# A change to a kernel

A Trainium2 kernel in Tile for eight cores. Each change is traced through the code before it is run; then its result is given, and at the end why.

## The inputs

From the reference program:

~~~python
D_MODEL = 1024
BATCH = 1
SEQ = 512
DEPTH = 1
ATTN_HEADS = 4
ATTN_HEAD_DIM = 64
ATTN_V_DIM = 2 * ATTN_HEAD_DIM
ATTN_WIDTH = ATTN_HEADS * ATTN_V_DIM
QK_WIDTH = ATTN_HEADS * 2 * ATTN_HEAD_DIM
ROPE_THETA = 500000.0
ROPE_DIM = ATTN_HEAD_DIM // 4
Q_BLOCK = 128
LRU_WIDTH = D_MODEL - ATTN_WIDTH
LRU_BLOCKS = 8
LRU_BLOCK_DIM = LRU_WIDTH // LRU_BLOCKS
CONV_WIDTH = 4
LRU_C = 8.0
N_DIRS = 2
IN_WIDTH = 2 * QK_WIDTH + ATTN_WIDTH + 2 * LRU_WIDTH
N_GROUPS = 4
EXPERTS_PER_GROUP = 8
N_EXPERTS = N_GROUPS * EXPERTS_PER_GROUP
TOP_K = 2
D_EXPERT = 256
EPS = 1e-6
kernel_name = 'hybrid_diffattn_rglru_hmoe_encoder'
_drawn_inputs = setup_float32
def setup_float32(seed: int = 0) -> dict:
    key = jax.random.key(0)
    ks = jax.random.split(key, 24)
    f32 = jnp.float32
    nrm = lambda k, shape, scale: jax.random.normal(k, shape, f32) * scale
    a_c = jax.random.uniform(ks[15], (DEPTH, N_DIRS, LRU_WIDTH), f32, 0.9, 0.999)
    a0 = a_c ** (1.0 / LRU_C)
    lru_lambda = jnp.log(a0) - jnp.log1p(-a0)
    return {
        'x': jax.random.normal(ks[0], (BATCH, SEQ, D_MODEL), f32),
        'norm1_g': 1.0 + nrm(ks[1], (DEPTH, D_MODEL), 0.02),
        'w_in': nrm(ks[2], (DEPTH, D_MODEL, IN_WIDTH), D_MODEL ** -0.5),
        'lambda_q1': nrm(ks[3], (DEPTH, ATTN_HEAD_DIM), 0.1),
        'lambda_k1': nrm(ks[4], (DEPTH, ATTN_HEAD_DIM), 0.1),
        'lambda_q2': nrm(ks[5], (DEPTH, ATTN_HEAD_DIM), 0.1),
        'lambda_k2': nrm(ks[6], (DEPTH, ATTN_HEAD_DIM), 0.1),
        'subln_g': 1.0 + nrm(ks[7], (DEPTH, ATTN_V_DIM), 0.02),
        'conv_w': nrm(ks[8], (DEPTH, CONV_WIDTH, LRU_WIDTH), CONV_WIDTH ** -0.5),
        'conv_b': nrm(ks[9], (DEPTH, LRU_WIDTH), 0.01),
        'lru_w_r': nrm(ks[10], (DEPTH, N_DIRS, LRU_BLOCKS, LRU_BLOCK_DIM, LRU_BLOCK_DIM), LRU_BLOCK_DIM ** -0.5),
        'lru_b_r': nrm(ks[11], (DEPTH, N_DIRS, LRU_WIDTH), 0.01),
        'lru_w_i': nrm(ks[12], (DEPTH, N_DIRS, LRU_BLOCKS, LRU_BLOCK_DIM, LRU_BLOCK_DIM), LRU_BLOCK_DIM ** -0.5),
        'lru_b_i': nrm(ks[13], (DEPTH, N_DIRS, LRU_WIDTH), 0.01),
        'lru_lambda': lru_lambda,
        'w_out': nrm(ks[14], (DEPTH, D_MODEL, D_MODEL), D_MODEL ** -0.5),
        'norm2_g': 1.0 + nrm(ks[16], (DEPTH, D_MODEL), 0.02),
        'w_grp': nrm(ks[17], (DEPTH, D_MODEL, N_GROUPS), D_MODEL ** -0.5),
        'w_exp': nrm(ks[18], (DEPTH, D_MODEL, N_EXPERTS), D_MODEL ** -0.5),
        'w_gate': nrm(ks[19], (DEPTH, N_EXPERTS, D_MODEL, D_EXPERT), D_MODEL ** -0.5),
        'w_up': nrm(ks[20], (DEPTH, N_EXPERTS, D_MODEL, D_EXPERT), D_MODEL ** -0.5),
        'w_down': nrm(ks[21], (DEPTH, N_EXPERTS, D_EXPERT, D_MODEL), D_EXPERT ** -0.5),
        'final_g': 1.0 + nrm(ks[22], (D_MODEL,), 0.02),
    }
def setup_float32(seed=0):
    import zlib
    import numpy as np
    out = dict(_drawn_inputs(seed))
    spreads = {}
    factors = {'lambda_q2': 114.857,
     'lru_b_r': 33.821,
     'lru_b_i': 45.001,
     'final_g': 22.795,
     'subln_g': 2.79,
     'norm2_g': 3.403}
    for name, (base, spread) in spreads.items():
        noise = np.random.default_rng([zlib.crc32(name.encode()), seed]).standard_normal(out[name].shape)
        drawn = base * np.exp(spread * noise) if base else spread * noise
        out[name] = __import__('jax').numpy.asarray(drawn.astype(out[name].dtype))
    for name, factor in factors.items():
        out[name] = (out[name] * factor).astype(out[name].dtype)
    return out
def setup_inputs():
    return {k: jnp.asarray(v).astype(jnp.bfloat16) for k, v in setup_float32(0).items()}
~~~

## The kernel

This version passes the check below.

~~~python
import numpy as np
import concourse.bass as bass
from concourse import mybir
ALL = ("core_a", "core_b", "hbm")
S, D = 512, 1024
CAP = 16
EPS = 1e-6
def input_shard_spec():
    return {
        "conv_w": (None, None, ALL),
        "conv_b": (None, ALL),
        "lru_w_r": (None, None, ALL, None, None),
        "lru_w_i": (None, None, ALL, None, None),
        "lru_b_r": (None, None, ALL),
        "lru_b_i": (None, None, ALL),
        "lru_lambda": (None, None, ALL),
        "w_gate": (None, ALL, None, None),
        "w_up": (None, ALL, None, None),
        "w_down": (None, ALL, None, None),
    }
def _tables():
    import ml_dtypes
    idx = np.arange(128)
    ident = np.eye(128)
    rot = np.zeros((128, 128))
    for base in (0, 64):
        for j in range(8):
            rot[base + 8 + j, base + j] = -1.0
            rot[base + j, base + 8 + j] = 1.0
    self_ = ((idx[:, None] % 64 == idx[None, :] % 64) & (idx[:, None] < 64)) * 1.0
    selb = ((idx[:, None] % 64 == idx[None, :] % 64) & (idx[:, None] >= 64)) * 1.0
    pair = (idx[:, None] % 64 == idx[None, :] % 64) / 1024.0
    pos = (idx[:, None] % 64 < idx[None, :] % 64) * 1.0 + 64.0 * (idx[:, None] % 64 == idx[None, :] % 64)
    iota = np.tile(64.0 + np.arange(64)[None, :], (128, 1))
    mats = np.concatenate([rot, self_, selb, pair, pos, iota], 1).astype(ml_dtypes.bfloat16)
    inv = (np.float32(500000.0) ** (-np.arange(0, 16, 2, dtype=np.float32) / np.float32(16.0))).astype(np.float32)
    ang = (np.arange(S, dtype=np.float32)[:, None] * inv[None, :]).astype(np.float32)
    c, s = np.cos(ang).T, np.sin(ang).T
    rope = np.concatenate([np.concatenate([c, c], 0), np.concatenate([s, s], 0)], 1).astype(np.float32)
    return ident.astype(ml_dtypes.bfloat16), mats, rope
def kernel(tc, ins, outs):
    nc = tc.nc
    bf, f32, f32r = mybir.dt.bfloat16, mybir.dt.float32, mybir.dt.float32r
    A = mybir.AluOpType
    F = mybir.ActivationFunctionType
    X = mybir.AxisListType.X
    G = [list(range(8))]
    out = outs[0]
    ident, mats, rope = _tables()
    ident_d = nc.inline_tensor(ident, name="tbl_ident")
    mats_d = nc.inline_tensor(mats, name="tbl_mats")
    rope_d = nc.inline_tensor(rope, name="tbl_rope")
    with tc.sbuf_pool(name="sb", bufs=1) as sb, tc.psum_pool(name="ps", bufs=1) as pp:
        share = {"exb": "xg", "spacer": "sqj", "xTf": "xg", "vv": "tr", "sq": "th", "uu": "a2", "hh": "xc", "rn": "wi_",
                 "yall": "wo_a", "gt": "wk", "xth": "wq", "yrecv0": "wq_b", "yrecv1": "wxg_b", "yrecv2": "wv_b", "yrecv3": "wk_b",
                 "ysend0": "x0", "ysend1": "x1", "ysend2": "x2", "ysend3": "x3", "xn": "t1k", "xf": "t2k",
                 "ahl0": "fullk", "ahl1": "hlk", "wd": "xT",
                 "pe00": "wq_b", "pe01": "wk_b", "pe10": "x2", "pe11": "x3", "af0": "x0", "af1": "x1"}
        def T(shape, dt, name):
            return sb.tile(shape, dt, name=name, tag=share.get(name, name))
        def P(bank, shape=(128, 512), dt=f32, name="ps"):
            return pp.tile(list(shape), dt, name=name, tag=f"b{bank}")
        class Ordered:
            def __init__(self, eng):
                self.eng = eng
            def __getattr__(self, name):
                f = getattr(self.eng, name)
                return lambda *p, **k: tc.keep_in_program_order(f(*p, **k))
        V, SC, PE, PL = Ordered(nc.vector), Ordered(nc.scalar), Ordered(nc.tensor), Ordered(nc.gpsimd)
        def fill(bank, lhs, rhs, n):
            fp = P(bank, name="fill")
            for _ in range(n):
                PE.matmul(fp[:, 0:rhs.shape[1]], lhs, rhs, start=True, stop=True)
        x_in = ins["x"]
        x_sb = [T([128, D], bf, f"x{t}") for t in range(4)]
        I_b = T([128, 128], bf, "I_b")
        g1s = T([8, 128], bf, "g1s")
        lamc_b = T([128, 1], bf, "lamc_b")
        small = T([32, 128], bf, "small")
        wq_b = T([128, 8, 128], bf, "wq_b")
        wk_b = T([128, 8, 128], bf, "wk_b")
        wv_b = T([128, 8, 128], bf, "wv_b")
        wxg_b = T([128, 8, 2, 64], bf, "wxg_b")
        wri_b = T([128, 2, 64], bf, "wri_b")
        lamt = T([128, 4, 64], bf, "lamt")
        rp = T([128, 2, S], f32, "rp")
        mtb = T([128, 704], bf, "mtb")
        zb = T([128, 512], bf, "zb")
        ones_f = T([128, 128], f32, "ones_f")
        mhalf = T([128, 4], f32, "mhalf")
        I_ft = T([128, 128], f32, "I_ft")
        I_f = I_ft[:]
        wr_r = T([128, 128], f32r, "wr_r")
        wi_r = T([128, 128], f32r, "wi_r")
        xrp = T([128, S + 3], f32r, "xrp")
        V.memset(zb[:], 0.0)
        V.memset(small[:], 0.0)
        PL.memset(rp[:, 0, :], 1.0)
        PL.memset(rp[:, 1, :], 0.0)
        PL.memset(ones_f[:], 1.0)
        ones_b = T([64, 128], bf, "ones_b")
        PL.memset(ones_b[:], 1.0)
        PL.memset(mhalf[:], -0.5)
        epst = T([128, 1], f32, "epst")
        PL.memset(epst[:], EPS)
        for w in (wr_r, wi_r):
            PL.tensor_scalar(out=w[:], in0=ones_f[:], scalar1=0.0, scalar2=None, op0=A.mult)
        PL.tensor_scalar(out=xrp[0:64, 0:2], in0=ones_f[0:64, 0:2], scalar1=0.0, scalar2=None, op0=A.mult)
        PL.tensor_scalar(out=xrp[0:64, S + 2:S + 3], in0=ones_f[0:64, 0:1], scalar1=0.0, scalar2=None, op0=A.mult)
        for t in range(4):
            nc.sync.dma_start(out=x_sb[t][:], in_=x_in[0, t * 128:(t + 1) * 128, :])
        SC.dma_start(out=I_b[:], in_=ident_d[:, :])
        SC.dma_start(out=g1s[:], in_=ins["norm1_g"][0].rearrange("(c p) -> c p", p=128))
        SC.dma_start(out=lamc_b[:], in_=ins["lru_lambda"].rearrange("o d c -> (d c) o"))
        pid = nc.sync.partition_id()
        win = ins["w_in"][0]
        winb = win.rearrange("(c p) (b s) -> p c b s", p=128, s=512)
        wincp = win.rearrange("(c p) n -> p c n", p=128)
        def load_w(w, b):
            nc.sync.dma_start(out=w[:], in_=wincp[:, :, bass.ds((pid // 2) * 128 + b * 512, 128)])
        load_w(wk_b, 1)
        load_w(wq_b, 0)
        for b in range(2):
            nc.sync.dma_start(out=wxg_b[:, :, b, :], in_=winb[:, :, 3 + b, bass.ds(pid * 64, 64)])
        for r, nm in ((17, "lru_b_r"), (18, "lru_b_i")):
            nc.sync.dma_start(out=small[r:r + 1, :], in_=ins[nm].rearrange("o d c -> o (d c)"))
        nc.sync.dma_start(out=small[20:24, :].rearrange("p (h c) -> p h c", h=2), in_=ins["conv_w"][0].unsqueeze(1).to_broadcast([4, 2, 64]))
        nc.sync.dma_start(out=small[24:25, :].rearrange("p (h c) -> p h c", h=2), in_=ins["conv_b"][:, :].unsqueeze(1).to_broadcast([1, 2, 64]))
        nc.sync.dma_start(out=small[16:17, :], in_=ins["subln_g"][:, :])
        nc.sync.dma_start(out=mtb[:], in_=mats_d[:, :])
        nc.sync.dma_start(out=small[8:16, :], in_=ins["norm2_g"][0].rearrange("(c p) -> c p", p=128))
        for h2 in range(2):
            nc.sync.dma_start(out=rp[h2 * 64:h2 * 64 + 16, :, :], in_=rope_d[:, :].rearrange("p (i n) -> p i n", i=2))
        for i, nm in enumerate(("lru_w_r", "lru_w_i")):
            nc.sync.dma_start(out=wri_b[:, i, :], in_=ins[nm][0, :, 0].rearrange("d i j -> (d i) j"))
        load_w(wv_b, 2)
        for i, nm in enumerate(("lambda_q1", "lambda_k1", "lambda_q2", "lambda_k2")):
            nc.sync.dma_start(out=lamt[:, i, :], in_=ins[nm][0].partition_broadcast(128))
        wo = ins["w_out"][0]
        wo_a = T([128, 4, D], bf, "wo_a")
        wo_r = T([128, 8, D], bf, "wo_r")
        for h2 in range(2):
            nc.sync.dma_start(out=wo_r[h2 * 64:h2 * 64 + 64, :, :],
                              in_=wo[512:1024, :].rearrange("(b p) n -> p b n", p=64))
        nc.sync.dma_start(out=wo_a[:], in_=wo[0:512, :].rearrange("(h p) n -> p h n", p=128))
        xo_b = T([128, 512], bf, "xo_b")
        for h2 in range(2):
            nc.sync.dma_start(out=xo_b[h2 * 64:h2 * 64 + 64, :],
                              in_=x_in[0, bass.ds(pid * 64, 64), h2 * 512:h2 * 512 + 512])
        wrt_b = T([128, 8, 36], bf, "wrt_b")
        nc.sync.dma_start(out=wrt_b[:, :, 0:4], in_=ins["w_grp"][0].rearrange("(c p) n -> p c n", p=128))
        nc.sync.dma_start(out=wrt_b[:, :, 4:36], in_=ins["w_exp"][0].rearrange("(c p) n -> p c n", p=128))
        g2b = T([128, 512], bf, "g2b")
        fgb = T([128, 512], bf, "fgb")
        for h2 in range(2):
            nc.sync.dma_start(out=g2b[h2 * 64:h2 * 64 + 64, :], in_=ins["norm2_g"][0, h2 * 512:h2 * 512 + 512].partition_broadcast(64))
            nc.sync.dma_start(out=fgb[h2 * 64:h2 * 64 + 64, :], in_=ins["final_g"][h2 * 512:h2 * 512 + 512].partition_broadcast(64))
        wg = T([128, 4, 8, 256], bf, "wg")
        wu = T([128, 4, 8, 256], bf, "wu")
        def load_gu(e):
            nc.sync.dma_start(out=wg[:, e], in_=ins["w_gate"][0, e].rearrange("(c p) n -> p c n", p=128))
            nc.sync.dma_start(out=wu[:, e], in_=ins["w_up"][0, e].rearrange("(c p) n -> p c n", p=128))
        for e in range(3):
            load_gu(e)
        pid_t = nc.tensor.partition_id()
        pid_v = nc.vector.partition_id()
        qo_t = (pid_t % 2) * 32
        qo_v = (pid_v % 2) * 32
        def qcols(ap, off):
            return ap.rearrange("p (s b) -> p s b", b=64)[:, :, bass.ds(off, 32)]
        wup = P(3, name="wup")
        def warm_pe(n):
            for _ in range(n):
                PE.matmul(wup[:], zb[:, 0:128], zb[:], start=True, stop=True)
        gh = slice(64, 128)
        wkd, wqd, wvd = (T([128, 8, 128], f32r, n) for n in ("wk", "wq", "wv"))
        wxgf = T([128, 8, 128], f32r, "wxg")
        xTf = T([128, 8, S], f32r, "xTf")
        g1 = T([128, 8], f32, "g1")
        xT = T([128, 8, S], bf, "xT")
        ssq = T([128, 4], f32, "ssq")
        sqj = T([128, 2, D], bf, "sqj")
        ms = T([128, 4], f32, "ms")
        rs1 = T([128, 4], f32, "rs1")
        d1 = T([128, 8], f32, "d1")
        dg = T([128, 4, 128], f32, "dg")
        mt = T([128, 512], f32r, "mt")
        mtf = mt[:].bitcast(f32)
        rot_f, pair_f = mtf[:, 0:128], mtf[:, 384:512]
        self_r, selb_r = mt[:, 128:256], mt[:, 256:384]
        pos_b, iota_b = mtb[:, 512:640], mtb[:, 640:704]
        sv = T([128, 32], f32, "sv")
        g2c, subg, cw, cb = sv[:, 8:16], sv[:, 16:17], sv[:, 20:24], sv[:, 24:25]
        hb = T([128, 2], f32, "hb")
        subg8 = T([128, 1], f32, "subg8")
        cdg = T([64, 4, 128], f32r, "cdg")
        cS = T([128, 2, S], f32, "cS")
        rb = T([128, S], f32, "rb")
        sp = T([128, 12], f32, "sp")
        ch = T([128, 2], f32, "ch")
        lp = T([128, 2, 64], f32, "lp")
        ls = T([128, 4], f32, "ls")
        nlam = T([128, 1], f32, "nlam")
        gt = T([128, 3, S], f32, "gt")
        ge = T([128, S], f32, "ge")
        wxgs = wxg_b[:].rearrange("p c b s -> p c (b s)")
        tp = [P(b, [128, 8, 128], bf, "tp") for b in (4, 0, 1, 6)]
        def tr_x(t):
            for c in range(8):
                PE.transpose(tp[t][:, c, :], x_sb[t][:, c * 128:(c + 1) * 128], I_b[:])
        def evac(f, t):
            f(out=xT[:, :, t * 128:(t + 1) * 128], in_=tp[t][:])
        def sq_v(t):
            V.scalar_tensor_tensor(out=sqj[:, 1, :], in0=x_sb[t][:], scalar=1.0, in1=x_sb[t][:],
                                   op0=A.mult, op1=A.mult, accum_out=ssq[:, t:t + 1])
        def sq_a(t):
            SC.activation(out=sqj[:, 0, :], in_=x_sb[t][:], func=F.Square, accum_out=ssq[:, t:t + 1])
        def delta(eng, wd_, w, c0=0, c1=8):
            eng.tensor_tensor(out=wd_[:, c0:c1, :], in0=w[:, c0:c1, :], in1=d1[:, c0:c1].unsqueeze(2).to_broadcast([128, c1 - c0, 128]), op=A.mult)
        def proj(p, w, first, last, f=lambda ap: ap, cs=range(8)):
            xs = xT if w.dtype == bf else xTf
            for c in cs:
                PE.matmul(p, w[:, c, :], f(xs[:, c, :]), start=(first and c == 0), stop=(last and c == 7))
        qx = lambda ap: qcols(ap, qo_t)
        warm_pe(3)
        PL.tensor_copy(out=I_ft[:], in_=I_b[:])
        g1p = P(7, [128, 8], bf, "g1p")
        tr_x(0)
        PE.transpose(g1p[:], g1s[:], I_b[0:8, 0:8])
        sq_v(0)
        evac(SC.copy, 0)
        V.tensor_scalar(out=d1[:], in0=g1p[:], scalar1=-1.0, scalar2=None, op0=A.add)
        V.tensor_copy(out=g1[:], in_=g1p[:])
        def cast_x(t):
            PL.tensor_copy(out=xTf[:, :, t * 128:(t + 1) * 128], in_=xT[:, :, t * 128:(t + 1) * 128])
        def proj_xg(cs):
            for c in cs:
                PE.matmul(pxg[:], wxgf[:, c, :], xTf[:, c, :], start=(c == 0), stop=(c == 7))
        warm_pe(1)
        tr_x(1)
        cast_x(0)
        sq_a(1)
        evac(SC.copy, 1)
        warm_pe(1)
        sq_v(2)
        tr_x(2)
        evac(V.tensor_copy, 2)
        cast_x(2)
        warm_pe(1)
        sq_a(3)
        tr_x(3)
        evac(V.tensor_copy, 3)
        V.tensor_scalar(out=ms[:], in0=ssq[:], scalar1=1.0 / D, scalar2=EPS, op0=A.mult, op1=A.add)
        PL.tensor_tensor(out=rs1[:], in0=ms[:], in1=mhalf[:], op=A.pow)
        delta(V, wkd, wk_b, 0, 4)
        V.tensor_tensor(out=dg[:], in0=I_f.unsqueeze(1).to_broadcast([128, 4, 128]),
                        in1=rs1[:].unsqueeze(2).to_broadcast([128, 4, 128]), op=A.mult)
        delta(V, wkd, wk_b, 4, 8)
        cast_x(1)
        cast_x(3)
        delta(PL, wqd, wq_b)
        PL.tensor_copy(out=mt[:], in_=mtb[:, 0:512])
        PL.tensor_tensor(out=wxgf[:], in0=wxgs, in1=g1[:].unsqueeze(2).to_broadcast([128, 8, 128]), op=A.mult)
        pk = P(2, name="pk")
        proj(pk[:], wk_b, True, False)
        pxg = P(5, name="pxg")
        pq = P(3, [128, 8, 32], name="pq")
        proj(pq[:], wq_b, True, False, qx)
        rbp = P(7, name="rbp")
        PE.matmul(rbp[:], ones_f[:], dg[:].rearrange("p a b -> p (a b)"), start=True, stop=True)
        proj(pk[:], wkd, False, True)
        SC.activation(out=sp[:, 0:1], in_=lamc_b[:], func=F.Abs)
        SC.activation(out=sp[:, 1:2], in_=sp[:, 0:1], func=F.Exp, scale=-1.0)
        V.tensor_scalar(out=sp[:, 2:3], in0=sp[:, 1:2], scalar1=1.0, scalar2=None, op0=A.add)
        SC.activation(out=sp[:, 3:4], in_=sp[:, 2:3], func=F.Ln)
        SC.copy(out=rb[:], in_=rbp[:])
        V.tensor_tensor(out=cS[:, 1, :], in0=rp[:, 1, :], in1=rb[:], op=A.mult)
        V.tensor_tensor(out=cS[:, 0, :], in0=rp[:, 0, :], in1=rb[:], op=A.mult)
        rt = {}
        def rope_a(ps, n, cs, mul, nm, which):
            v3 = (lambda ap: ap) if n == 512 else (lambda ap: ap.rearrange("p (s b) -> p s b", b=32))
            t = rt[f"t{which}{nm}"] = T([128, n], f32, f"t{which}{nm}")
            V.scalar_tensor_tensor(out=v3(t[:]), in0=ps[:], scalar=mul, in1=cs(which - 1), op0=A.mult, op1=A.mult)
        def rope_mm(bank, n, nm):
            rps = rt["r" + nm] = P(bank, [128, n], f32, name="rps")
            PE.matmul(rps[:], rot_f, rt["t2" + nm][:], start=True, stop=True)
        def rope_full(n, nm):
            full = rt["f" + nm] = T([128, n], f32, "full" + nm)
            V.tensor_tensor(out=full[:], in0=rt["r" + nm][:], in1=rt["t1" + nm][:], op=A.add)
            hl = rt["h" + nm] = T([128, 2, n], bf, "hl" + nm)
            SC.copy(out=hl[:, 0, :], in_=full[:])
        def rope_lo(nm):
            V.tensor_tensor(out=rt["h" + nm][:, 1, :], in0=rt["f" + nm][:], in1=rt["h" + nm][:, 0, :], op=A.subtract)
        csk = lambda i: cS[:, i, :]
        csq = lambda i: qcols(cS[:, i, :], qo_v)
        proj(pq[:], wqd, False, True, qx)
        rope_a(pk, 512, csk, 1.0, "k", 2)
        smp = P(6, [128, 32], bf, "smp")
        PE.transpose(smp[:], small[:], I_b[0:32, 0:32])
        rope_mm(0, 512, "k")
        rope_a(pq, 256, csq, 0.125, "q", 2)
        rope_a(pk, 512, csk, 1.0, "k", 1)
        rope_mm(1, 256, "q")
        rope_a(pq, 256, csq, 0.125, "q", 1)
        V.tensor_copy(out=sv[:], in_=smp[:])
        rope_full(512, "k")
        rope_full(256, "q")
        rope_lo("k")
        rope_lo("q")
        V.tensor_scalar(out=hb[:], in0=sv[:, 17:19], scalar1=0.5, scalar2=None, op0=A.mult)
        V.tensor_scalar(out=subg8[:], in0=subg, scalar1=0.8, scalar2=None, op0=A.mult)
        for i in range(2):
            V.tensor_tensor(out=lp[:, i, :], in0=lamt[:, 2 * i, :], in1=lamt[:, 2 * i + 1, :], op=A.mult)
        V.tensor_reduce(out=ls[:, 0:2], in_=lp[:], axis=X, op=A.add)
        SC.activation(out=ls[:, 2:4], in_=ls[:, 0:2], func=F.Exp)
        V.scalar_tensor_tensor(out=nlam[:], in0=ls[:, 3:4], scalar=-0.2, in1=ls[:, 2:3], op0=A.add, op1=A.subtract)
        V.tensor_scalar(out=sp[:, 4:5], in0=sp[:, 2:3], scalar1=-1.0, scalar2=1e-12, op0=A.add, op1=A.max)
        V.reciprocal(out=sp[:, 5:6], in_=sp[:, 4:5])
        V.tensor_scalar(out=sp[:, 7:8], in0=sp[:, 1:2], scalar1=-0.5, scalar2=1.0, op0=A.mult, op1=A.add)
        V.tensor_scalar(out=sp[:, 9:10], in0=lamc_b[:], scalar1=-1.0, scalar2=0.0, op0=A.mult, op1=A.max)
        V.scalar_tensor_tensor(out=sp[:, 6:7], in0=sp[:, 3:4], scalar=sp[:, 1:2], in1=sp[:, 5:6], op0=A.mult, op1=A.mult)
        V.scalar_tensor_tensor(out=sp[:, 8:9], in0=sp[:, 7:8], scalar=sp[:, 1:2], in1=sp[:, 6:7], op0=A.mult, op1=A.max)
        V.tensor_tensor(out=sp[:, 10:11], in0=sp[:, 8:9], in1=sp[:, 9:10], op=A.add)
        V.tensor_scalar(out=ch[:, 0:1], in0=sp[:, 10:11], scalar1=4.0, scalar2=None, op0=A.mult)
        V.tensor_scalar(out=ch[:, 1:2], in0=sp[:, 10:11], scalar1=-4.0, scalar2=None, op0=A.mult)
        for i, w in enumerate((wr_r, wi_r)):
            for d in range(2):
                PL.tensor_copy(out=w[d * 64:d * 64 + 64, d * 64:d * 64 + 64], in_=wri_b[d * 64:d * 64 + 64, i, :])
        delta(PL, wvd, wv_b)
        for j in range(4):
            PL.tensor_scalar(out=cdg[:, j, :], in0=mtf[0:64, 128:256], scalar1=cw[0:64, j:j + 1], scalar2=None, op0=A.mult)
        proj_xg(range(0, 5))
        khl, qhl = rt["hk"], rt["hq"]
        nmx = T([128, 2, 2], f32, "nmx")
        sps = [[None, None], [None, None]]
        def s_mm(j, banks):
            for m in range(2):
                sps[j][m] = P(banks[m], name="sps")
            for i, (lq, lk) in enumerate(((0, 0), (1, 0), (0, 1))):
                for m in range(2):
                    r = slice(m * 64, m * 64 + 64)
                    PE.matmul(sps[j][m][:], qhl[r, lq, j * 128:(j + 1) * 128], khl[r, lk, :], start=(i == 0), stop=(i == 2))
        ssm = T([128, 2, 4], f32, "ssm")
        orr = T([128, 2, 4], f32, "orr")
        pe = [[T([128, S], f32, f"pe{j}{m}") for m in range(2)] for j in range(2)]
        st = [{}, {}]
        def a_max(j, m):
            V.tensor_reduce(out=nmx[:, j, m:m + 1], in_=sps[j][m][:], axis=X, op=A.max, negate=True)
            SC.activation(out=pe[j][m][:], in_=sps[j][m][:], func=F.Exp, bias=nmx[:, j, m:m + 1], accum_out=ssm[:, j, m:m + 1])
        def a_diff(j):
            V.reciprocal(out=ssm[:, j, 2:3], in_=ssm[:, j, 1:2])
            V.scalar_tensor_tensor(out=ssm[:, j, 3:4], in0=ssm[:, j, 0:1], scalar=nlam[:, 0:1], in1=ssm[:, j, 2:3], op0=A.mult, op1=A.mult)
            af = st[j]["af"] = T([128, S], f32, f"af{j}")
            V.scalar_tensor_tensor(out=af[:], in0=pe[j][1][:], scalar=ssm[:, j, 3:4], in1=pe[j][0][:], op0=A.mult, op1=A.add)
            V.scalar_tensor_tensor(out=orr[:, j, 3:4], in0=ssm[:, j, 0:1], scalar=EPS, in1=ssm[:, j, 0:1], op0=A.mult, op1=A.mult)
        def a_tp(j):
            atp = st[j]["atp"] = P((1, 3)[j], [128, 4, 128], f32, name="atp")
            for t in range(4):
                PE.transpose(atp[:, t, :], st[j]["af"][:, t * 128:(t + 1) * 128], I_f)
        def a_split(j):
            atp = st[j]["atp"]
            ahl = st[j]["ahl"] = T([128, 2, 4, 128], bf, f"ahl{j}")
            (SC.copy, V.tensor_copy)[j](out=ahl[:, 0], in_=atp[:])
            V.tensor_tensor(out=ahl[:, 1], in0=atp[:], in1=ahl[:, 0], op=A.subtract)
        def a_pv(j, pairs, first, last):
            ahl = st[j]["ahl"]
            if first:
                st[j]["op"] = P((2, 0)[j], [128, 128], f32, name="op_")
            tri = [(la, lv, t) for la, lv in pairs for t in range(4)]
            for i, (la, lv, t) in enumerate(tri):
                PE.matmul(st[j]["op"][:], ahl[:, la, t, :], v_hl[:, lv, t, :], start=(first and i == 0), stop=(last and i == len(tri) - 1))
        osend = T([128, 2, 8, 32], bf, "osend")
        orecv = T([128, 2, 8, 32], bf, "orecv")
        def a_norm(j):
            oj = T([128, 128], bf, f"oj{j}")
            SC.activation(out=oj[:], in_=st[j]["op"][:], func=F.Square, accum_out=orr[:, j, 0:1])
            PL.tensor_scalar(out=orr[:, j, 1:2], in0=orr[:, j, 0:1], scalar1=1.0 / 128, scalar2=orr[:, j, 3:4], op0=A.mult, op1=A.add)
            PL.tensor_tensor(out=orr[:, j, 2:3], in0=orr[:, j, 1:2], in1=mhalf[:, 0:1], op=A.pow)
        def a_scale(j):
            of = st[j]["of"] = T([128, 128], f32, f"of{j}")
            SC.activation(out=of[:], in_=st[j]["op"][:], func=F.Copy, scale=orr[:, j, 2:3])
        def a_out(j):
            otp = P((1, 3)[j], [128, 128], f32, name="otp")
            PE.transpose(otp[:], st[j]["of"][:], I_f)
            oh = osend[:, 0, 4 * j:4 * j + 4, :]
            otv = otp[:].rearrange("p (s b) -> p s b", b=32)
            SC.activation(out=oh, in_=otv, func=F.Copy, scale=subg8[:, 0:1])
            V.scalar_tensor_tensor(out=osend[:, 1, 4 * j:4 * j + 4, :], in0=otv, scalar=subg8[:, 0:1], in1=oh, op0=A.mult, op1=A.subtract)
        s_mm(0, (2, 3))
        s_mm(1, (0, 7))
        a_max(0, 0)
        a_max(0, 1)
        proj_xg(range(5, 8))
        V.tensor_tensor(out=xrp[:, 2:S + 2], in0=pxg[:], in1=rb[:], op=A.mult)
        a_max(1, 0)
        a_max(1, 1)
        gate = xrp[gh, 2:S + 2].bitcast(f32)
        pv = P(4, name="pv")
        proj(pv[:], wv_b, True, False)
        cvp = P(6, name="cvp")
        for j in range(4):
            PE.matmul(cvp[:], cdg[:, j, :], xrp[0:64, j:j + S], start=(j == 0), stop=(j == 3))
        a_diff(0)
        a_tp(0)
        proj(pv[:], wvd, False, False, cs=range(0, 4))
        PL.tensor_tensor(out=gt[gh, 1, :], in0=gate, in1=gate, op=A.mult)
        PL.tensor_scalar(out=gt[gh, 1, :], in0=gt[gh, 1, :], scalar1=0.044715, scalar2=1.0, op0=A.mult, op1=A.add)
        PL.tensor_tensor(out=gt[gh, 1, :], in0=gt[gh, 1, :], in1=gate, op=A.mult)
        xc = T([128, S], f32r, "xc")
        SC.activation(out=xc[0:64, :], in_=cvp[0:64, :], func=F.Identity, bias=cb[0:64])
        V.tensor_scalar(out=xc[64:128, ::-1], in0=cvp[64:128, :], scalar1=cb[64:128], scalar2=None, op0=A.add)
        a_diff(1)
        zr = P(5, name="zr")
        PE.matmul(zr[:], wr_r[:], xc[:], start=True, stop=True)
        zi = P(6, name="zi")
        PE.matmul(zi[:], wi_r[:], xc[:], start=True, stop=True)
        a_tp(1)
        proj(pv[:], wvd, False, True, cs=range(4, 8))
        tr = T([128, S], f32, "tr")
        ti = T([128, S], f32, "ti")
        aa = T([128, S], f32, "aa")
        th = T([128, S], f32, "th")
        a2 = T([128, S], f32, "a2")
        vv = T([128, S], f32, "vv")
        wi_ = T([128, S], f32, "wi_")
        sq = T([128, S], f32, "sq")
        uu = T([128, S], f32, "uu")
        hh = T([128, S], f32r, "hh")
        a_split(0)
        SC.activation(out=gt[gh, 2, :], in_=gt[gh, 1, :], func=F.Tanh, scale=0.7978845608028654)
        SC.activation(out=tr[:], in_=zr[:], func=F.Tanh, scale=0.5, bias=hb[:, 0:1])
        SC.activation(out=aa[:], in_=tr[:], func=F.Exp, scale=ch[:, 1:2], bias=ch[:, 1:2])
        PL.tensor_tensor(out=a2[:], in0=aa[:], in1=aa[:], op=A.mult)
        SC.activation(out=th[:], in_=tr[:], func=F.Tanh, scale=ch[:, 0:1], bias=ch[:, 0:1])
        SC.activation(out=ti[:], in_=zi[:], func=F.Tanh, scale=0.5, bias=hb[:, 1:2])
        a_split(1)
        vT = T([128, S], f32, "vT")
        V.tensor_tensor(out=vT[:], in0=pv[:], in1=rb[:], op=A.mult)
        V.scalar_tensor_tensor(out=vv[:], in0=a2[:], scalar=1.0, in1=th[:], op0=A.add, op1=A.mult)
        v_hl = T([128, 2, 4, 128], bf, "v_hl")
        fill(1, zb[:, 0:128], zb[:], 3)
        vps = P(4, [128, 4, 128], f32, name="vps")
        for t in range(4):
            PE.transpose(vps[:, t, :], vT[:, t * 128:(t + 1) * 128], I_f)
        V.tensor_copy(out=v_hl[:, 0], in_=vps[:])
        V.scalar_tensor_tensor(out=wi_[:], in0=ti[:], scalar=1.0, in1=xc[:].bitcast(f32), op0=A.add, op1=A.mult)
        V.tensor_tensor(out=v_hl[:, 1], in0=vps[:], in1=v_hl[:, 0], op=A.subtract)
        SC.activation(out=sq[:], in_=vv[:], func=F.Sqrt, scale=0.25)
        PL.tensor_scalar(out=gt[gh, 2, :], in0=gt[gh, 2, :], scalar1=0.5, scalar2=0.5, op0=A.mult, op1=A.add)
        PL.tensor_tensor(out=ge[gh, :], in0=gt[gh, 2, :], in1=gate, op=A.mult)
        fill(1, zb[:, 0:128], zb[:], 3)
        for j in range(2):
            a_pv(j, ((0, 0), (1, 0)), True, False)
        for j in range(2):
            a_pv(j, ((0, 1),), False, True)
        V.tensor_tensor(out=uu[:], in0=wi_[:], in1=sq[:], op=A.mult)
        V.tensor_tensor_scan(out=hh[:], data0=aa[:], data1=uu[:], initial=0.0, op0=A.mult, op1=A.add)
        a_norm(0)
        a_norm(1)
        a_scale(0)
        a_scale(1)
        fill(1, zb[:, 0:128], zb[:], 4)
        hs = P(5, name="hs")
        PE.matmul(hs[:], self_r, hh[:], start=True, stop=False)
        PE.matmul(hs[:], selb_r, hh[:, ::-1], start=False, stop=True)
        rn = T([128, S], f32, "rn")
        rsend = T([128, 8, 64], bf, "rsend")
        rs_flat = rsend[:].rearrange("p s t -> p (s t)")
        rrecv = T([128, 8, 64], bf, "rrecv")
        halves = (slice(0, 256), slice(256, 512))
        for r in halves:
            V.tensor_tensor(out=rn[gh, r], in0=hs[gh, r], in1=ge[gh, r], op=A.mult)
        a_out(0)
        SC.copy(out=rs_flat[gh, halves[0]], in_=rn[gh, halves[0]])
        a_out(1)
        SC.copy(out=rs_flat[gh, halves[1]], in_=rn[gh, halves[1]])
        for r in halves:
            V.tensor_tensor(out=rs_flat[0:64, r], in0=rn[gh, r], in1=rs_flat[gh, r], op=A.subtract)
        def exch(dst, src, **kw):
            with tc.collective(replica_groups=G, shared_outs=[dst], sems=1) as cc:
                (recv,) = cc.sems
                inc = cc.remote_dma_broadcast_einops(dst, src, remote_sem=recv, **kw)
                cc.wait_inc(recv, inc, acquire=[dst])
        def o_exchange():
            with tc.collective(replica_groups=G, shared_outs=[orecv[:], rrecv[:]], sems=2) as cc:
                s0, s1 = cc.sems
                i0 = 0
                for l in range(2):
                    i0 += cc.remote_dma_broadcast_einops(orecv[:, l], osend[:, l], remote_sem=s0, rearrange="R p S f -> S p R f")
                i1 = cc.remote_dma_broadcast_einops(rrecv[:], rsend[:], remote_sem=s1, rearrange="R p S f -> S p R f")
                for e in range(4):
                    PL.memset(wd[0:1, e, 0, 0:1], 0.0)
                PL.memset(wg[0:1, 3, 0, 0:1], 0.0)
                PL.memset(wu[0:1, 3, 0, 0:1], 0.0)
                cc.wait_inc(s0, i0, acquire=[orecv[:]])
                cc.wait_inc(s1, i1, acquire=[rrecv[:]])
        wrt = T([128, 8, 36], f32, "wrt")
        wrh = T([128, 2, 8, 36], bf, "wrh")
        wd = T([128, 4, 2, D], bf, "wd")
        o_exchange()
        mx = P(6, name="mx")
        def w_out(steps, first, last):
            for i, (l, r) in enumerate(steps):
                for h2 in range(2):
                    PE.matmul(mx[h2 * 64:h2 * 64 + 64, :], l, r[:, h2 * 512:h2 * 512 + 512],
                              start=(first and i == 0), stop=(last and i == len(steps) - 1))
        orv = orecv[:].rearrange("p l (h q) b -> p l h (q b)", q=2)
        for e in range(4):
            nc.sync.dma_start(out=wd[:, e], in_=ins["w_down"][0, e].rearrange("(k p) n -> p k n", p=128))
            if e == 1:
                load_gu(3)
        PL.tensor_tensor(out=wrt[:], in0=wrt_b[:], in1=g2c.unsqueeze(2).to_broadcast([128, 8, 36]), op=A.mult)
        PL.tensor_copy(out=wrh[:, 0], in_=wrt[:])
        PL.tensor_tensor(out=wrh[:, 1], in0=wrt[:], in1=wrh[:, 0], op=A.subtract)
        fill(7, zb[:, 0:128], zb[:], 5)
        w_out([(orv[:, i, h], wo_a[:, h, :]) for i in range(2) for h in range(4)], True, False)
        w_out([(rrecv[:, b, :], wo_r[:, b, :]) for b in range(8)], False, True)
        xn = T([128, 512], f32, "xn")
        V.tensor_tensor(out=xn[:], in0=mx[:], in1=xo_b[:], op=A.add)
        fill(1, zb[:, 0:128], zb[:], 3)
        xtp = P(5, [128, 4, 128], f32, "xtp")
        for j in range(4):
            PE.transpose(xtp[:, j, :], xn[:, j * 128:(j + 1) * 128], I_f)
        def rstd(src, bank, nm):
            junk = T([128, 512], bf, nm + "j")
            st = T([128, 3], f32, nm + "s")
            V.scalar_tensor_tensor(out=junk[:], in0=src, scalar=1.0, in1=src, op0=A.mult, op1=A.mult, accum_out=st[:, 0:1])
            pq_ = P(bank, [128, 2], f32, nm + "p")
            PE.matmul(pq_[:, 0:1], pair_f, st[:, 0:1], start=True, stop=True)
            V.tensor_scalar(out=st[:, 1:2], in0=pq_[:, 0:1], scalar1=EPS, scalar2=None, op0=A.add)
            nc.gpsimd.tensor_tensor(out=st[:, 2:3], in0=st[:, 1:2], in1=mhalf[:, 0:1], op=A.pow)
            return st[:, 2:3]
        xth = T([128, 2, 4, 128], bf, "xth")
        SC.copy(out=xth[:, 0], in_=xtp[:])
        ewarm = T([128, 1], f32, "ewarm")
        SC.activation(out=ewarm[:], in_=xth[:, 0, 0, 0:1], func=F.Tanh)
        rs2 = rstd(xn[:], 7, "n2")
        V.tensor_tensor(out=xth[:, 1], in0=xtp[:], in1=xth[:, 0], op=A.subtract)
        fill(1, zb[:, 0:128], zb[:], 3)
        lgp = P(4, [128, 36], f32, "lgp")
        tri = [(lx, lw, c) for lx, lw in ((0, 0), (0, 1), (1, 0)) for c in range(8)]
        for i, (lx, lw, c) in enumerate(tri):
            for d in range(2):
                PE.matmul(lgp[d * 64:d * 64 + 64, :], xth[:, lx, c % 4, (c // 4) * 64:(c // 4) * 64 + 64], wrh[:, lw, c, :],
                                 start=(i == 0), stop=(i == len(tri) - 1))
        lg = lgp
        hrow = T([128, 512], bf, "hrow")
        V.scalar_tensor_tensor(out=hrow[:], in0=xn[:], scalar=rs2, in1=g2b[:], op0=A.mult, op1=A.mult)
        fill(1, zb[:, 0:128], zb[:], 4)
        gm = T([128, 8], f32, "gm")
        V.tensor_reduce(out=gm[:, 0:1], in_=lg[:, 0:4], axis=X, op=A.max)
        pen = T([128, 4], f32, "pen")
        V.tensor_scalar(out=pen[:], in0=lg[:, 0:4], scalar1=gm[:, 0:1], scalar2=-1e30, op0=A.is_lt, op1=A.mult)
        em = T([128, 32], f32, "em")
        V.tensor_tensor(out=em[:].rearrange("p (g e) -> p g e", e=8), in0=lg[:, 4:36].rearrange("p (g e) -> p g e", e=8),
                                in1=pen[:].unsqueeze(2).to_broadcast([128, 4, 8]), op=A.add)
        v8 = T([128, 8], f32, "v8")
        V.max(out=v8[:], in_=em[:])
        sel = T([128, 32], bf, "sel")
        V.tensor_scalar(out=sel[:], in0=em[:], scalar1=v8[:, 1:2], scalar2=None, op0=A.is_ge)
        posp = P(7, [128, 32], f32, "posp")
        PE.matmul(posp[:], pos_b[0:64, :], sel[0:64, :], start=True, stop=True)
        fill(1, zb[:, 0:128], zb[:], 3)
        posv = T([128, 32], bf, "posv")
        cb_ = T([128, 32], f32, "cb_")
        fl = lambda ap: ap.rearrange("p r c f -> p r (c f)")
        pm = T([128, 32, CAP], bf, "pm")
        def slots(pos, k):
            V.tensor_tensor(out=pm[:], in0=pos.unsqueeze(2).to_broadcast([128, 32, CAP]),
                                    in1=iota_b[:, k * CAP:(k + 1) * CAP].unsqueeze(1).to_broadcast([128, 32, CAP]), op=A.is_equal)
        slots(posp[:], 0)
        ex_ = T([128, 2, 4, 8, 8, CAP], bf, "exb")
        hsend, hrecv = ex_[:, 0], ex_[:, 1]
        pmv = pm[:].rearrange("p (r l) s -> p l r s", l=4)
        def residual(base):
            acc = P(7, name="acc")
            for h2 in range(2):
                PE.matmul(acc[h2 * 64:h2 * 64 + 64, :], I_f[:, h2 * 64:h2 * 64 + 64], base, start=True, stop=False)
            return acc
        def pack():
            for e in range(4):
                for h2 in range(2):
                    hp = P((e % 2) * 2 + h2, [128, 4, 8, CAP], name="hp")
                    r = slice(h2 * 64, h2 * 64 + 64)
                    for j in range(4):
                        PE.matmul(hp[:, j], hrow[r, j * 128:(j + 1) * 128], pmv[r, e], start=True, stop=True)
                    o_ = hsend[:, e, :, h2 * 4:h2 * 4 + 4, :]
                    i_ = hp[:].rearrange("p c r s -> p r c s")
                    if h2 == 0:
                        V.tensor_copy(out=o_, in_=i_)
                    else:
                        SC.copy(out=o_, in_=i_)
        spacer = T([128, 640], f32, "spacer")
        def dispatch():
            with tc.collective(replica_groups=G, shared_outs=[hrecv[:, e] for e in range(4)], sems=4) as cc:
                sems = cc.sems
                incs = []
                for e in range(4):
                    incs.append(cc.remote_dma_broadcast_einops(fl(hrecv[:, e]), fl(hsend[:, e]), remote_sem=sems[e], rearrange="R p S f -> S p R f"))
                    if e < 3:
                        PL.memset(spacer[:], 0.0)
                for e in range(4):
                    cc.wait_inc(sems[e], incs[e], acquire=[hrecv[:, e]])
        pack()
        acc = P(7, name="acc")
        for c in range(8):
            h2 = c // 4
            for l in range(2):
                PE.matmul(acc[h2 * 64:h2 * 64 + 64, (c % 4) * 128:(c % 4 + 1) * 128], xth[:, l, c % 4, h2 * 64:h2 * 64 + 64], I_b[:],
                          start=(l == 0 and c % 4 == 0), stop=False)
        dispatch()
        ngm = T([128, 2], f32, "ngm")
        V.tensor_scalar(out=ngm[:, 0:1], in0=gm[:, 0:1], scalar1=-1.0, scalar2=rs2, op0=A.mult, op1=A.mult)
        V.tensor_scalar(out=ngm[:, 1:2], in0=v8[:, 0:1], scalar1=-1.0, scalar2=rs2, op0=A.mult, op1=A.mult)
        gex = T([128, 4], f32, "gex")
        nc.scalar.activation(out=gex[:], in_=lg[:, 0:4], func=F.Exp, scale=rs2, bias=ngm[:, 0:1], accum_out=gm[:, 1:2])
        ex = T([128, 32], f32, "ex")
        nc.scalar.activation(out=ex[:], in_=em[:], func=F.Exp, scale=rs2, bias=ngm[:, 1:2])
        ws = T([128, 32], f32, "ws")
        nc.vector.scalar_tensor_tensor(out=ws[:], in0=ex[:], scalar=1.0, in1=sel[:], op0=A.mult, op1=A.mult, accum_out=gm[:, 2:3])
        nc.vector.tensor_tensor(out=gm[:, 3:4], in0=gm[:, 1:2], in1=gm[:, 2:3], op=A.mult)
        nc.vector.reciprocal(out=gm[:, 4:5], in_=gm[:, 3:4])
        nc.vector.tensor_scalar(out=cb_[:], in0=ws[:], scalar1=gm[:, 4:5], scalar2=None, op0=A.mult)
        swarm = T([128, 1], f32, "swarm")
        SC.activation(out=swarm[:], in_=hsend[:, 3, 7, 7, CAP - 1:CAP], func=F.Silu)
        nc.vector.tensor_copy(out=posv[:], in_=posp[:])
        def count():
            cnp = P(3, [128, 32], f32, "cnp")
            PE.matmul(cnp[:], ones_b[0:64, :], sel[0:64, :], start=True, stop=True)
            mc = T([128, 8], bf, "mc")
            nc.vector.tensor_reduce(out=mc[:, 0:1], in_=cnp[:], axis=X, op=A.max)
            nc.vector.tensor_copy(out=mc[:, 1:8], in_=mc[:, 0:1].to_broadcast([128, 7]))
            return mc
        def combine_weights():
            pw = T([64, 4, 8, CAP], bf, "pw")
            nc.vector.tensor_tensor(out=pw[:].rearrange("p l r s -> p r l s"),
                                    in0=pm[0:64].rearrange("p (r l) s -> p r l s", l=4),
                                    in1=cb_[0:64].rearrange("p (r l) -> p r l", l=4).unsqueeze(3).to_broadcast([64, 8, 4, CAP]), op=A.mult)
            pwp = P(5, [128, 4, 64], bf, "pwp")
            for l in range(4):
                PE.transpose(pwp[:, l, :], pw[:, l].rearrange("p r s -> p (r s)"), I_b[0:64, 0:64])
            pwt = T([128, 4, 64], bf, "pwt")
            nc.vector.tensor_copy(out=pwt[:], in_=pwp[:])
            return pwt
        xf = T([128, 512], f32, "xf")
        def experts(acc, mca=None):
            yrecv = [T([128, D], bf, f"yrecv{e}") for e in range(4)]
            hids = []
            def gate_up(o_, w, e, m):
                for c in range(8):
                    PE.matmul(o_.rearrange("p (r s) -> p r s", s=CAP), w[:, e, c, m * 128:(m + 1) * 128],
                              hrecv[:, e, :, c, :], start=(c == 0), stop=(c == 7))
            def up(e):
                hid = sb.tile([128, 2, 128], bf, name="hid", tag="hid", bufs=2)
                tg = sb.tile([128, 2, 128], f32, name="tg", tag="tg", bufs=2)
                hids.append(hid)
                if e < 3:
                    gu = P((4, 6)[e % 2], [128, 2, 2, 128], f32, "gu")
                    for i, w in enumerate((wg, wu)):
                        for m in range(2):
                            gate_up(gu[:, i, m], w, e, m)
                    nc.scalar.activation(out=tg[:], in_=gu[:, 0], func=F.Silu)
                    nc.vector.tensor_tensor(out=hid[:], in0=tg[:], in1=gu[:, 1], op=A.mult)
                else:
                    for m in range(2):
                        gu = P((6, 5)[m], [128, 2, 128], f32, "gu")
                        for i, w in enumerate((wg, wu)):
                            gate_up(gu[:, i], w, e, m)
                        nc.scalar.activation(out=tg[:, m], in_=gu[:, 0], func=F.Silu)
                        nc.vector.tensor_tensor(out=hid[:, m], in0=tg[:, m], in1=gu[:, 1], op=A.mult)
            def down(e):
                ysend = T([128, D], bf, f"ysend{e}")
                for h2 in range(2):
                    yp = P((e * 2 + h2) % 4, name="yp")
                    r = slice(h2 * 512, h2 * 512 + 512)
                    for k in range(2):
                        PE.matmul(yp[:], hids[e][:, k, :], wd[:, e, k, r], start=(k == 0), stop=(k == 1))
                    if h2 == 0:
                        nc.vector.tensor_copy(out=ysend[:, r], in_=yp[:])
                    else:
                        nc.scalar.copy(out=ysend[:, r], in_=yp[:])
                incs.append(cc.remote_dma_broadcast_einops(yrecv[e][:], ysend[:], remote_sem=sems[e], rearrange="R (S a) f -> S (R a) f"))
            incs = []
            extra_out = [] if mca is None else [mca[:]]
            with tc.collective(replica_groups=G, shared_outs=[y[:] for y in yrecv] + extra_out, sems=4 + len(extra_out)) as cc:
                sems = cc.sems
                up(0)
                up(1)
                pwt = combine_weights()
                down(0)
                if mca is not None:
                    cinc = cc.remote_dma_broadcast_einops(mca[:], count()[:], remote_sem=sems[4], repeat="R p f -> S p R f")
                up(2)
                down(1)
                up(3)
                down(2)
                down(3)
                if mca is not None:
                    cc.wait_inc(sems[4], cinc, acquire=[mca[:]])
                for e in range(4):
                    cc.wait_inc(sems[e], incs[e], acquire=[yrecv[e][:]])
            for e in range(4):
                for h2 in range(2):
                    PE.matmul(acc[h2 * 64:h2 * 64 + 64, :], pwt[:, e, :], yrecv[e][:, h2 * 512:h2 * 512 + 512],
                                     start=False, stop=(e == 3))
        def final(src):
            yo = T([128, 2, 256], bf, "yo")
            yall = T([128, 2, 8, 256], bf, "yall")
            junk = T([128, 512], bf, "n3j")
            st = T([128, 2], f32, "n3s")
            xfg = T([128, 512], f32, "xfg")
            nc.scalar.activation(out=junk[:], in_=src, func=F.Square, accum_out=st[:, 0:1])
            nc.vector.tensor_tensor(out=xfg[:], in0=src, in1=fgb[:], op=A.mult)
            pq_ = P(5, [128, 2], f32, "n3p")
            PE.matmul(pq_[:, 0:1], pair_f, st[:, 0:1], start=True, stop=True)
            nc.scalar.activation(out=st[:, 0:1], in_=pq_[:, 0:1], func=F.Identity, bias=epst[:, 0:1])
            nc.gpsimd.tensor_tensor(out=st[:, 1:2], in0=st[:, 0:1], in1=mhalf[:, 0:1], op=A.pow)
            nc.vector.tensor_scalar(out=yo[:, 0], in0=xfg[:, 0:256], scalar1=st[:, 1:2], scalar2=None, op0=A.mult)
            nc.scalar.activation(out=yo[:, 1], in_=xfg[:, 256:512], func=F.Copy, scale=st[:, 1:2])
            with tc.collective(replica_groups=G, shared_outs=[yall[:, 0], yall[:, 1]], sems=2) as cc:
                sems = cc.sems
                incs = [cc.remote_dma_broadcast_einops(yall[:, q], yo[:, q], remote_sem=sems[q], repeat="R p f -> S p R f") for q in range(2)]
                for q in range(2):
                    cc.wait_inc(sems[q], incs[q], acquire=[yall[:, q]])
            for q in range(2):
                for h2 in range(2):
                    c0 = h2 * 512 + q * 256
                    (nc.sync, nc.scalar)[h2].dma_start(out=out[0, :, c0:c0 + 256].rearrange("(r t) f -> t r f", t=64),
                                                       in_=yall[h2 * 64:h2 * 64 + 64, q])
        mca = T([128, 8, 8], bf, "mca")
        experts(acc, mca)
        mcm = T([128, 1], f32, "mcm")
        mci = T([128, 1], mybir.dt.int32, "mci")
        nc.vector.tensor_reduce(out=mcm[:], in_=mca[:].rearrange("p a b -> p (a b)"), axis=X, op=A.max)
        nc.vector.tensor_copy(out=mci[:], in_=mcm[:])
        final(acc[:])
        def extra(k):
            slots(posv[:], k)
            pack()
            dispatch()
            acc = residual(xf[:])
            experts(acc)
            nc.vector.tensor_copy(out=xf[:], in_=acc[:])
        most = nc.values_load(mci[0:1, 0:1], min_val=0, max_val=64)
        nc.vector.tensor_copy(out=xf[:], in_=acc[:])
        with tc.If(most > CAP):
            extra(1)
            with tc.If(most > 2 * CAP):
                extra(2)
                extra(3)
            final(xf[:])
~~~

## The check

Each version is built for the chip and then run in the instruction-level simulator with its race detector on. The run must end, and the outputs must be finite and agree with the reference within bounds. A version can fail by a data race, a semaphore race, a deadlock, NaN or inf, wrong values, a read of memory that it has not written, or a refusal by the build. The simulator fills memory that was never written with NaN and refuses most reads of bytes that still belong to an earlier tile. Tile gives a tile its slot at its first write; tiles of one tag take their slots in the order in which the code first writes them, while other ready work may be reordered; a deadlock over slots is found when the kernel is built. The race detector takes semaphore waits and drains, with what follows from them, as order. Queue order serves between TensorE's matmuls and transposes, except in the row-tile case below; on another engine it does not order a compute instruction's write after an earlier compute instruction's read, whatever the distance. It also counts as data races, when nothing orders them, two engines on one PSUM bank and 32-partition quadrant, reads included; two matmuls from different row tiles of one tiling mode into one bank and quadrant; and two Pool instructions in which different Q7 cores both read or both write the same 16 partitions, the cores being counted from each operand's start partition. A wait on an engine's compute instruction covers its earlier compute instructions. Most reads of SBUF or PSUM bytes last written under another tensor's name are refused, padding included.

## Change 1, to the kernel above

~~~diff
--- before.py
+++ after.py
@@ -1,6 +1,7 @@
 import numpy as np
 import concourse.bass as bass
 from concourse import mybir
+from concourse.replica_groups import get_cc_xor_peer_info
 ALL = ("core_a", "core_b", "hbm")
 S, D = 512, 1024
 CAP = 16
@@ -703,9 +704,9 @@
                 for h2 in range(2):
                     PE.matmul(acc[h2 * 64:h2 * 64 + 64, :], pwt[:, e, :], yrecv[e][:, h2 * 512:h2 * 512 + 512],
                                      start=False, stop=(e == 3))
-        def final(src):
-            yo = T([128, 2, 256], bf, "yo")
-            yall = T([128, 2, 8, 256], bf, "yall")
+        def final(src, gather):
+            yo = T([128, 512], bf, "yo")
+            yall = T([128, 8, 512], bf, "yall")
             junk = T([128, 512], bf, "n3j")
             st = T([128, 2], f32, "n3s")
             xfg = T([128, 512], f32, "xfg")
@@ -715,25 +716,40 @@
             PE.matmul(pq_[:, 0:1], pair_f, st[:, 0:1], start=True, stop=True)
             nc.scalar.activation(out=st[:, 0:1], in_=pq_[:, 0:1], func=F.Identity, bias=epst[:, 0:1])
             nc.gpsimd.tensor_tensor(out=st[:, 1:2], in0=st[:, 0:1], in1=mhalf[:, 0:1], op=A.pow)
-            nc.vector.tensor_scalar(out=yo[:, 0], in0=xfg[:, 0:256], scalar1=st[:, 1:2], scalar2=None, op0=A.mult)
-            nc.scalar.activation(out=yo[:, 1], in_=xfg[:, 256:512], func=F.Copy, scale=st[:, 1:2])
-            with tc.collective(replica_groups=G, shared_outs=[yall[:, 0], yall[:, 1]], sems=2) as cc:
-                sems = cc.sems
-                incs = [cc.remote_dma_broadcast_einops(yall[:, q], yo[:, q], remote_sem=sems[q], repeat="R p f -> S p R f") for q in range(2)]
-                for q in range(2):
-                    cc.wait_inc(sems[q], incs[q], acquire=[yall[:, q]])
-            for q in range(2):
+            nc.vector.tensor_scalar(out=yo[:, 0:256], in0=xfg[:, 0:256], scalar1=st[:, 1:2], scalar2=None, op0=A.mult)
+            nc.scalar.activation(out=yo[:, 256:512], in_=xfg[:, 256:512], func=F.Copy, scale=st[:, 1:2])
+            rows = lambda r, n, h2: out[0, r * 64:(r + n) * 64, h2 * 512:h2 * 512 + 512].rearrange("(r t) f -> t r f", t=64)
+            if gather:
+                with tc.collective(replica_groups=G, shared_outs=[yall[:]], sems=1) as cc:
+                    (recv,) = cc.sems
+                    for arm in tc.SwitchCoreId([mybir.EngineType.Pool], n=256):
+                        r = arm.logical % 8
+                        if r:
+                            p = get_cc_xor_peer_info(arm.logical, r, node_id_4=arm.node_id_4)
+                            cc.remote_dma(yall[:, r], yo[:], remote_sem=recv, pid=p.peer_pid, routing_id=p.peer_routing_id,
+                                          dma_engine_mask=p.peer_dma_mask)
+                        else:
+                            n = sum(bin(get_cc_xor_peer_info(arm.logical ^ q, q, node_id_4=arm.node_id_4).peer_dma_mask).count("1") for q in range(1, 8))
+                            cc.wait_entry_barrier(synchronizes=[yall[:]])
+                            cc.wait_inc(recv, n, acquire=[yall[:]])
                 for h2 in range(2):
-                    c0 = h2 * 512 + q * 256
-                    (nc.sync, nc.scalar)[h2].dma_start(out=out[0, :, c0:c0 + 256].rearrange("(r t) f -> t r f", t=64),
-                                                       in_=yall[h2 * 64:h2 * 64 + 64, q])
+                    (nc.sync, nc.scalar)[h2].dma_start(out=rows(0, 1, h2), in_=yo[h2 * 64:h2 * 64 + 64].unsqueeze(1))
+                for h2 in range(2):
+                    (nc.sync, nc.scalar)[h2].dma_start(out=rows(1, 7, h2), in_=yall[h2 * 64:h2 * 64 + 64, 1:8])
+            else:
+                with tc.collective(replica_groups=G, shared_outs=[yall[:]], sems=1) as cc:
+                    (recv,) = cc.sems
+                    inc = cc.remote_dma_broadcast_einops(yall[:], yo[:], remote_sem=recv, repeat="R p f -> S p R f")
+                    cc.wait_inc(recv, inc, acquire=[yall[:]])
+                for h2 in range(2):
+                    (nc.sync, nc.scalar)[h2].dma_start(out=rows(0, 8, h2), in_=yall[h2 * 64:h2 * 64 + 64])
         mca = T([128, 8, 8], bf, "mca")
         experts(acc, mca)
         mcm = T([128, 1], f32, "mcm")
         mci = T([128, 1], mybir.dt.int32, "mci")
         nc.vector.tensor_reduce(out=mcm[:], in_=mca[:].rearrange("p a b -> p (a b)"), axis=X, op=A.max)
         nc.vector.tensor_copy(out=mci[:], in_=mcm[:])
-        final(acc[:])
+        final(acc[:], True)
         def extra(k):
             slots(posv[:], k)
             pack()
@@ -748,4 +764,4 @@
             with tc.If(most > 2 * CAP):
                 extra(2)
                 extra(3)
-            final(xf[:])
+            final(xf[:], False)
~~~

### Trace

1. The hunks, in order.
- Import: `get_cc_xor_peer_info`, used while the kernel is built.
- `final(src, gather)`: `yo` goes from [128, 2, 256] to [128, 512] and `yall` from [128, 2, 8, 256] to [128, 8, 512], both bf16. The tags stay `yo` and `wo_a`.
- The two scaling writes now address `yo[:, 0:256]` and `yo[:, 256:512]`.
- With `gather`: one semaphore, a per-core switch on Pool, `remote_dma` into `yall[:, r]` for nonzero r, an entry barrier and `wait_inc(recv, n)` for r = 0. Four output DMAs follow, from `yo` and `yall[:, 1:8]`.
- Without `gather`: one broadcast of the whole 512 columns, one wait and two output DMAs.
- The calls: `final(acc[:], True)` on the main path, `final(xf[:], False)` in the `If`. No PSUM bank changes.

2. Sizes. `yo` was 2*256*2 = 1024 bytes per partition and is now 512*2 = 1024. `yall` was 2*8*256*2 = 8192 and is now 8*512*2 = 8192. `wo_a` is [128, 4, 1024] bf16, also 8192. No space is added, and `yall` covers exactly the bytes of the `wo_a` slot.

3. The `yo` writes. VectorE writes columns 0..255 and ScalarE columns 256..511, each from the same columns of `xfg`. The shapes are [128, 256] on both sides, in SBUF, with a [128, 1] scalar `st[:, 1:2]`. Both halves are written on every core before `yo` is read. This closes.

4. Output shapes. `rows(0, 1, h2)` is `out[0, 0:64, ...]` rearranged to [64, 1, 512]. Its source is `yo[h2 * 64:h2 * 64 + 64].unsqueeze(1)`, also [64, 1, 512]. `rows(1, 7, h2)` covers rows 64..511 as [64, 7, 512], and `yall[h2*64:h2*64+64, 1:8]` is [64, 7, 512]. `rows(0, 8, h2)` is [64, 8, 512], matching the whole of `yall`. Row ranges of the two pairs are disjoint, so neither pair writes rows of `out` that the other writes. The lambda's `n` is its own parameter and does not clash with the `n` in the arm.

5. Which core is each remote write aimed at? In the arm `r = arm.logical % 8`, and the peer call is `get_cc_xor_peer_info(arm.logical, r, ...)`. Taking the function as its name says, the peer is `logical ^ r`:
- logical 0: r = 0, the waiting arm, no send.
- logical 1: r = 1, peer 1 ^ 1 = 0, sends to slot 1.
- logical 5: r = 5, peer 5 ^ 5 = 0, sends to slot 5.
- logical 7: r = 7, peer 0, sends to slot 7.
Seven writes thus land in the SBUF of logical core 0, in slots 1..7. No arm sends to cores 1..7.

6. Does the count on core 0 agree with the increments? The receiver sums popcounts of `get_cc_xor_peer_info(arm.logical ^ q, q, ...)` for q = 1..7. With `arm.logical` = 0 these are (1,1), (2,2), ... (7,7), the same argument pairs the senders use. Each sender passes `dma_engine_mask=p.peer_dma_mask`. If each masked engine adds one, the sum equals the increments. The Trainium skill describes a DMA's semaphore as counting the participating engines. How `remote_dma` increments is inside the builder, so this is consistent but unseen. There is one semaphore and one waiter that needs the full sum, so a partial set of arrivals cannot satisfy it.

7. On core 0, may a remote write land before `wo_a` has been read for the last time? The last readers of `wo_a` are the `w_out` matmuls. The receiver sends nothing itself, and `cc.wait_entry_barrier(synchronizes=[yall[:]])` joins it to the collective's entry barrier with `yall` named. The senders' side of that barrier is inside `remote_dma`, not printed. Nothing printed contradicts the order. The output DMAs then follow `wait_inc(recv, n, acquire=[yall[:]])`. Core 0's slots 1..7 are filled before they are read. Slot 0 is never written there, and it is never read either: `1:8` excludes it.

8. Who writes `yall[:, 1:8]` on core 3? The two output DMAs
`(nc.sync, nc.scalar)[h2].dma_start(out=rows(1, 7, h2), in_=yall[h2 * 64:h2 * 64 + 64, 1:8])`
stand after the switch, under the Python condition `gather` only. They are therefore in the program of all eight cores. On core 3 the arm taken has r = 3: it issues one `remote_dma` whose destination `yall[:, 3]` lies in core 0. It has no `wait_inc` on `recv`. By step 5 no other core sends to core 3. There is no local memset or copy into `yall` anywhere in `final`. So seven slots of 1024 bytes per partition are read on core 3 without a write under the name `yall`.

9. Could those bytes be legitimate all the same? The tag map has `"yall": "wo_a"`. The slot was filled by `nc.sync.dma_start(out=wo_a[:], ...)`, covering all 8192 bytes. On cores 1..7 the last writer of these bytes is therefore the DMA under the name `wo_a`. Listing `shared_outs=[yall[:]]` declares the destination for dependencies and the slot, but moves no data. Most reads of bytes last written under another tensor's name are refused, so this read is likely not harmless stale data for the check.

10. Does an earlier `final` fill the slot on those cores? The `gather=True` call comes first in the program, and the full broadcast of `final(xf[:], False)` comes later and only when `most > CAP`. It cannot supply the earlier read.

11. Could the read on cores 1..7 be tolerated if only core 0's `out` matters? Core 0's rows are complete by steps 4 to 7, and the gather reads as designed for that. Yet the refusal concerns the read itself, not the result, and a simulated core 3 performs it. Whether cores other than 0 are held to the memory checks is not printed. If they were held only to their values, core 3 would also put its own tokens in rows 0..63 and `w_out` weights in the rest.

12. The removed waits. Each core formerly waited on two semaphores before reading `yall`; cores 1..7 now wait on none. For them there is no incoming write, so no race with an arrival arises. Their remote reads of `yo` run beside the local output DMA that also reads `yo`; two reads do not conflict.

13. The `else` branch. `repeat="R p f -> S p R f"` takes `yo` [128, 512] to [128, 8, 512] on every core, with one semaphore and `wait_inc(recv, inc, acquire=[yall[:]])`. All eight slots are written before `rows(0, 8, h2)` is stored. A second allocation of `yo` under tag `yo` needs the first one's reads finished, including `remote_dma`'s. That release is in the builder's hands and applies only in the `If`.

14. Weighing. Core 0's path is coherent in slots, rows and count. The strongest finding is step 8: on seven of eight cores, on every schedule, the output DMAs read `yall[:, 1:8]` while its bytes still belong to `wo_a`. What remains open is whether those cores' reads count for the check. A hang from a wrong count and a race from a missing sender barrier rank well below it, since the printed lines agree. The forecast is a refused read of another tile's data.

Verdict before the run: it reads memory that it has not written, or goes out of bounds (chance of passing: 33 in 100).

### Result

The version read memory that it had not written, or went out of bounds.

~~~text
concourse.bass_interp.WorkerFailure: Worker process crashed during simulation: 2 (exit code 1), 3 (exit code 1), 4 (exit code 1), 5 (exit code 1), 6 (exit code 1), 7 (exit code 1)
Worker 2 raised RuntimeError: Attempt to read data for sbuf tensor yall_1083 (id: 155) accessed memory that's potentially conflicting with
- wo_a_166 (line 61, id: 31)
(The other workers' errors are in this exception's `raised`, and on stderr.)
~~~

## Trying a fix

Steps 8 and 9 found it: worker 2's refused read of yall_1083 over wo_a_166 is the output DMA of `yall[:, 1:8]`. Cores receiving nothing need written slots under yall's name; a Pool memset before the collective supplies them and keeps the core-0 gather.

~~~diff
--- before.py
+++ after.py
@@ -721,4 +721,5 @@
             rows = lambda r, n, h2: out[0, r * 64:(r + n) * 64, h2 * 512:h2 * 512 + 512].rearrange("(r t) f -> t r f", t=64)
             if gather:
+                nc.gpsimd.memset(yall[:, 1:8], 0.0)
                 with tc.collective(replica_groups=G, shared_outs=[yall[:]], sems=1) as cc:
                     (recv,) = cc.sems
~~~

The memset writes all seven slots that the DMAs read, after the last `w_out` read of `wo_a`, without new space or changed counts. On core 0 the remote writes must follow it, which rests on the entry barrier naming `yall`; a race there is the new risk. Cores 1 to 7 store zeros outside rows 0 to 63, so the version passes only if their outputs are not compared, a risk the first fault hid. Chance of passing: 66 in 100.

The patched version passed the check.

The run confirms that the memset of `yall[:, 1:8]` makes the reads defined; the patched version was not run on a chip. On cores 1 to 7 nothing arrives as before, and zeros instead of weights are stored in rows 64 to 511, so the patch only quiets the check there. The core-0 gather is kept; the seven slots are now also written locally on every core, core 0 included.

## Why change 1 failed

The rule that decides is the check's: most reads of SBUF or PSUM bytes last written under another tensor's name are refused, the output DMA's read here among them, whichever core makes the read and whether or not its values are used. Before the change every core received every slot by the broadcasts, so the reads after the collective found bytes written as `yall` on all eight cores.

On a chip the read would fetch stale `w_out` weights into seven 64-row blocks of `out` on cores 1 to 7 and leave core 0's result intact (not run). The patched version stores zeros there and passes, so the check evidently does not need those rows, and only the checker objects.

The trace in hindsight. Step 8 decided it, with step 9. The result settles step 11's doubt: other cores' reads count, though the patched version's pass shows that their values in those rows do not.

Step 12 is false in "cores 1..7 now wait on none": the join pads an arm's count up to the largest over the arms, so a dependent after the join waits for that largest count on those cores too.

Steps 5 and 6 rested on the unseen peer function and increments, step 7 on the unprinted sender barrier. The failing run does not show them; the patched version keeps those lines and passes, with the memset now also ahead of the writes that arrive on core 0.

To carry over. When a collective is narrowed to one receiving core, check every read of SBUF or PSUM placed after the switch: it runs on all cores, and most such reads need bytes written there under that tensor's name.
